# A change to a kernel

A Trainium2 kernel in Tile. Each change is traced through the code before it is run; then its result is given, and at the end why.

## The inputs

From the reference program:

~~~python
D_MODEL = 1024
BATCH = 1
SEQ = 2048
DEPTH = 1
D_MIX = 2 * D_MODEL
D_ATT = D_MIX // 2
ATT_HEAD_DIM = 64
ATT_HEADS = D_ATT // ATT_HEAD_DIM
ATT_STEPS = 128
DILATIONS = (1, 4, 16)
D_SSM = D_MIX - D_ATT
SSM_HEAD_DIM = 64
SSM_HEADS = D_SSM // SSM_HEAD_DIM
SSM_GROUPS = 2
SSM_STATE = 128
CONV_WIDTH = 4
CHUNK = 128
D_CONV = D_SSM + 2 * SSM_GROUPS * SSM_STATE
D_IN_PROJ = 4 * D_ATT + D_SSM + D_CONV + SSM_HEADS
SPLITS = (D_ATT, 2 * D_ATT, 3 * D_ATT, 4 * D_ATT, 4 * D_ATT + D_SSM, 4 * D_ATT + D_SSM + D_CONV)
NORM_EPS = 1e-5
kernel_name = 'hybrid_dilated_attn_ssd_block'
_drawn_inputs = setup_inputs
def setup_inputs(seed: int = 0) -> dict:
    key = jax.random.key(seed)
    ks = jax.random.split(key, 14)
    beta = (8.0 * DEPTH) ** -0.25
    f32 = jnp.float32
    x = jax.random.normal(ks[0], (BATCH, SEQ, D_MODEL), f32)
    col_scale = np.ones((D_IN_PROJ,), np.float32)
    col_scale[2 * D_ATT:3 * D_ATT] = beta
    col_scale[4 * D_ATT + D_SSM:4 * D_ATT + 2 * D_SSM] = beta
    w_in = jax.random.normal(ks[1], (DEPTH, D_MODEL, D_IN_PROJ), f32) * (D_MODEL ** -0.5) * jnp.asarray(col_scale)
    conv_w = jax.random.normal(ks[2], (DEPTH, CONV_WIDTH, D_CONV), f32) * (CONV_WIDTH ** -0.5)
    conv_b = 0.02 * jax.random.normal(ks[3], (DEPTH, D_CONV), f32)
    dt0 = jnp.exp(jax.random.uniform(ks[4], (DEPTH, SSM_HEADS), f32, math.log(1e-3), math.log(1e-1)))
    dt_bias = dt0 + jnp.log(-jnp.expm1(-dt0))
    a_log = jnp.log(jax.random.uniform(ks[5], (DEPTH, SSM_HEADS), f32, 1.0, 16.0))
    d_skip = 1.0 + 0.1 * jax.random.normal(ks[6], (DEPTH, SSM_HEADS), f32)
    att_norm_g = 1.0 + 0.1 * jax.random.normal(ks[7], (DEPTH, D_ATT), f32)
    ssm_norm_g = 1.0 + 0.1 * jax.random.normal(ks[8], (DEPTH, D_SSM), f32)
    w_out = jax.random.normal(ks[9], (DEPTH, D_MIX, D_MODEL), f32) * (D_MIX ** -0.5) * beta
    ln_g = 1.0 + 0.1 * jax.random.normal(ks[10], (DEPTH, D_MODEL), f32)
    ln_b = 0.02 * jax.random.normal(ks[11], (DEPTH, D_MODEL), f32)
    return {'x': x, 'w_in': w_in, 'conv_w': conv_w, 'conv_b': conv_b, 'dt_bias': dt_bias,
            'a_log': a_log, 'd_skip': d_skip, 'att_norm_g': att_norm_g, 'ssm_norm_g': ssm_norm_g,
            'w_out': w_out, 'ln_g': ln_g, 'ln_b': ln_b}
def setup_inputs(seed=0):
    import zlib
    import numpy as np
    out = dict(_drawn_inputs(seed))
    spreads = {}
    factors = {'conv_b': 3.806, 'ln_b': 2.849, 'd_skip': 2.683}
    for name, (base, spread) in spreads.items():
        noise = np.random.default_rng([zlib.crc32(name.encode()), seed]).standard_normal(out[name].shape)
        drawn = base * np.exp(spread * noise) if base else spread * noise
        out[name] = __import__('jax').numpy.asarray(drawn.astype(out[name].dtype))
    for name, factor in factors.items():
        out[name] = (out[name] * factor).astype(out[name].dtype)
    return out
~~~

## The kernel

This version passes the check below. Parts that the changes do not touch are left out, as marked.

~~~python
from contextlib import ExitStack
import numpy as np
import concourse.bass as bass
import concourse.tile as tile
from concourse import mybir
from concourse._compat import with_exitstack
F32 = mybir.dt.float32
F32R = mybir.dt.float32r
AF = mybir.ActivationFunctionType
OP = mybir.AluOpType
PSUM = bass.MemoryType.PSUM
DRAM = bass.MemoryType.DRAM
S = 2048
D = 1024
NR = 16
NJ = 128
# ... lines 17 to 22 left out
def hybrid_layer(ctx, tc, xb, xc, w52, wv, wdt, convw, convb, dtb, alog, dskp, gcol, wout,
# ... lines 24 to 53 left out
    nc.gpsimd.memset(epst, EPS)
    gc = consts.tile([128, 16], F32, name="gc")
    LEFT = ("B11", "T1", "B21", "T2", "B22", "T4", "T3")
    with ExitStack() as c1:
        pp = c1.enter_context(tc.tile_pool(name="pp", bufs=5, space=PSUM))
        ss = c1.enter_context(tc.tile_pool(name="ss", bufs=3, space=PSUM))
        tp = c1.enter_context(tc.tile_pool(name="tp", bufs=1, reuse_waits="tile"))
        T = {}
        def home(nm, x, dt=F32R):
            return tp.tile([128, 4, 512], dt, name=f"T{nm}{x}")
        wp = c1.enter_context(tc.tile_pool(name="wp", bufs=1, reuse_waits="tile"))
        ev = c1.enter_context(tc.tile_pool(name="ev", bufs=6, reuse_waits="tile"))
        late = c1.enter_context(tc.tile_pool(name="late", bufs=1))
        sd, H = None, None
        later, count = {}, [0]
        def after(n, f):
            later.setdefault(count[0] + n, []).append(f)
        def flush():
            while later.get(count[0]):
# ... lines 73 to 96 stand in the diff
                    if "X" in (o, a, b):
                        x, y, z = [v if n == "X" else v[:, 0] for n, v in ((o, x), (a, y), (b, z))]
                    nc.vector.tensor_tensor(x, y, z, op=OP.subtract)
            def split(self, nm, src, ks):
                if ks[0] == 0:
                    T[nm] = [home(nm, x) for x in "hl"]
                for s in self.cut(ks, (src,)):
                    h, l, r = T[nm][0][:, s], T[nm][1][:, s], self.at(src, s)
                    if src == "X":
                        h, l = h[:, 0], l[:, 0]
                    nc.scalar.copy(h, r)
                    nc.vector.tensor_tensor(l, r, h.bitcast(F32), op=OP.subtract)
# ... lines 109 to 119 stand in the diff
                if place:
                    getattr(self, f)(*a, ks, place)
                else:
                    getattr(self, f)(*a, ks)
        def column_load(q, ct0, ct1, queue, part=False):
            def load(nm, ct, h):
                q[nm] = wp.tile([128, 4, 128], F32, name="wr", bufs=7)
                queue.dma_start(q[nm], w52[ct][:, 4 * h:4 * h + 4, :])
            def first():
                if not part:
                    q["S1"] = wp.tile([128, 4, 128], F32, name="wr", bufs=7)
# ... lines 131 to 147 stand in the diff
            def __getitem__(self, i):
                if i not in self.t:
                    if self.wide:
                        self.t[i] = wp.tile([128, 2, 4, 256], F32R, name="w", bufs=3)
                    elif i == 4:
                        self.t[i] = wp.tile([128, 2, 4, 128], F32R, name="w4")
                    else:
                        j, x = (i // 2, i % 2) if i < 4 else (2, i - 5)
                        if j not in self.two:
                            self.two[j] = wp.tile([128, 2, 2, 4, 128], F32R, name="w", bufs=3)
                        self.t[i] = self.two[j][:, x]
                return self.t[i]
# ... lines 160 to 173 stand in the diff
            def third():
                tt("A12", "A12", "A11")
                two(3, "A11")
            return two, [lambda: two(0, "A11"), sums, lambda: two(1, "S1"), lambda: two(2, "A12"),
                         lambda: tt("A11", "S1", "A11"), third,
                         lambda: two(4, "A12"), lambda: two(5, "A22"), lambda: two(6, "A21")]
        def column_reload(W, u, q):
            def step(i):
                t = W[i]
                if i in SUMS:
                    nc.gpsimd.dma_start(t.rearrange("p a k c -> p (a k c)"), d_wc[u, i])
                else:
                    nm = {0: "A11", 2: "A12", 5: "A22"}[i]
                    nc.scalar.copy(t[:, 0], q[nm])
                    nc.gpsimd.tensor_tensor(t[:, 1], q[nm], t[:, 0].bitcast(F32), op=OP.subtract)
            return [lambda i=i: step(i) for i in range(7)]
        def wide_reload(W, s):
            def step(i):
                nc.gpsimd.dma_start(W[i].rearrange("p a k c -> p (a k c)"), d_wv[s, i])
            return [lambda i=i: step(i) for i in range(7)]
        def keep(ps):
            e = ev.tile([128, 512], F32, name="ev")
            nc.scalar.copy(e, ps)
            return e
        def products(W, fin, to=None):
            def mm(ps, i, start=True):
                w, (th, tl) = W[i], T[LEFT[i]]
                for k in range(4):
                    nc.tensor.matmul(ps, w[:, 0, k], th[:, k], start=start and k == 0, stop=False,
                                     skip_group_check=not start)
                    nc.tensor.matmul(ps, w[:, 0, k], tl[:, k], start=False, stop=False,
                                     skip_group_check=not start)
                    nc.tensor.matmul(ps, w[:, 1, k], th[:, k], start=False, stop=(k == 3),
                                     skip_group_check=not start)
            def put(ci, q, a, e, op=OP.add):
                if to:
                    v = lambda x: x.rearrange("p (s j) -> p s j", j=NJ)
                    nc.vector.tensor_tensor(to(ci, q), v(a), v(e), op=op)
                else:
                    nc.vector.tensor_tensor(e, a, e, op=op)
                after(1, lambda: fin(ci, q, e))
            pa, pd, pc, pb = [pp.tile([128, 512], F32, name="pp") for _ in range(4)]
            mm(pa, 0)
            p1 = keep(pa)
            flush()
            mm(pc, 1)
            p5 = keep(pc)
            flush()
            mm(pb, 2)
            put(0, 0, pb, p1)
            flush()
            mm(pa, 3, False)
            u2 = keep(pa)
            flush()
            mm(pc, 4, False)
            put(0, 1, pc, u2)
            flush()
            mm(pd, 5)
            p4 = keep(pd)
            flush()
            mm(pa, 6, False)
            put(1, 1, pa, p5)
            put(1, 0, pa, p4, OP.subtract)
            flush()
        def wide_products(W, fin, ramp=False):
            def mm(ps, i, start=True):
                w, (th, tl) = W[i], T[LEFT[i]]
                order = [(r, k) for r in range(4) for k in range(4)]
                if ramp and i < 4:
                    order.sort(key=lambda x: x[1])
                for r, k in order:
                    o, t = ps[r // 2][:, 256 * (r % 2):256 * (r % 2) + 256], slice(r * NJ, r * NJ + NJ)
                    for j in range(3):
# ... lines 247 to 252 stand in the diff
                    after(1, lambda b=b: fin(ci, q, b, e[b]))
# ... lines 254 to 269 stand in the diff
            mm(pc, 4, False)
            put(0, 1, pc, u2)
            flush()
            pd = [ss.tile([128, 512], F32, name="ss") for _ in range(2)]
            mm(pd, 5)
            p4 = both(pd)
            flush()
            mm(pa, 6, False)
            put(1, 1, pa, p5)
            put(1, 0, pa, p4, OP.subtract)
            flush()
        def fin_v(s, p):
            def f(ci, q, b, e):
                for x in range(2):
                    nc.sync.dma_start(dap(d_v[0], 4 * (8 * p + 4 * q + 2 * b + x) * D + 512 * s + 256 * ci,
                                          [[64 * D, 32], [D, 4], [1, 256]]), e[:, 256 * x:256 * x + 256])
            return f
        def steps_of(p, pool):
            raw = pool.tile([128, 8, 16], F32, name="wd")
            nc.sync.dma_start(raw, wdt)
            wd = pool.tile([128, 8, 32], F32R, name="wdr")
            got = []
            def halves():
# ... lines 293 to 309 stand in the diff
                    for r in range(4):
                        nc.tensor.transpose(ps[:, 128 * x + 32 * r:128 * x + 32 * r + 32],
                                            e[0:32, r * NJ:r * NJ + NJ], ident[0:32, 0:32])
                y = pool.tile([128, 3, 4, 32], F32, name="dt4")
                nc.scalar.copy(y, ps[:, 0:384].rearrange("p (x r c) -> p x r c", x=3, r=4))
                add = lambda o, a, b: nc.vector.tensor_tensor(o, a, b, op=OP.add)
                z = y[:, :, :, 0:16]
                add(z, z, y[:, :, :, 16:32])
                add(z[:, 2], z[:, 2], z[:, 0])
                nc.sync.dma_start(d_dt[:, 8 * p:8 * p + 8].rearrange("p (x r) c -> p x r c", x=2), z[:, 1:3])
            return halves, sums, turn
        def split_w(e, hf, raw, t):
            g = gc[:, e:e + 1]
            nc.scalar.activation(t[:, 0], raw, AF.Copy, scale=g)
            nc.vector.scalar_tensor_tensor(t[:, 1], raw, g, t[:, 0].bitcast(F32), op0=OP.mult, op1=OP.subtract)
            after(2, lambda: nc.gpsimd.dma_start(d_wo[e][:, :, hf * 512:hf * 512 + 512], t.bitcast(F32)))
        def wout_load(pool, j):
            e, hf = j // 2, j % 2
            raw = pool.tile([128, 512], F32, name="woraw", bufs=3)
            nc.scalar.dma_start(raw, wout[e * 128:e * 128 + 128, hf * 512:hf * 512 + 512])
            after(3, lambda: split_w(e, hf, raw, pool.tile([128, 2, 512], F32R, name="wot", bufs=4)))
        def fin_z(p, i):
            def f(ci, q, e):
                nc.scalar.activation(e, e, AF.Silu)
                s = 512 * (2 * p + q)
                nc.sync.dma_start(d_za[i + ci][:, s:s + 512], e)
            return f
        def fin_qk(p, i, to):
            def f(ci, q, e):
                s = 512 * (2 * p + q)
                nc.sync.dma_start(to[i + ci][:, s:s + 512], e)
            return f
        def fin_zs(p, i):
            t = cp.tile([128, 16, 2, 8, 8], F32, name="ez", bufs=1)
            def f(ci, q, e):
                nc.scalar.activation(t[:, :, ci, 4 * q:4 * q + 4].rearrange("p n r j -> p r n j"),
                                     e.rearrange("p (r n j) -> p r n j", r=4, j=8), AF.Silu)
                if (ci, q) == (1, 0):
                    nc.sync.dma_start(dap(d_zs[i // 4], 256 * p + i % 4 * 64,
                                          [[512, 128], [128 * 512, 16], [1, 128]]),
                                      t.rearrange("p n c r j -> p n (c r j)"))
            return f
        def fin_u(i):
            def f(ci, q, e):
                nc.sync.dma_start(d_cu[i + ci][:, q], e)
            return f
        def conv_tile(i, U):
# ... lines 357 to 361 left out
            U.append(u)
        def conv_fin(i, U):
            def f(ci, q, e):
                nc.vector.tensor_copy(U[ci][:, 1 + q, 1:NJ], U[ci][:, 17 + q, 0:NJ - 1])
                if (ci, q) in ((1, 0), (0, 1)):
                    for n, g in conv_steps(U[ci], i + ci):
                        after(n + (3 if i == 10 else 5) * ci, g)
            return f
        def conv_steps(U, i):
            acc, out = {}, []
            def first(c):
                acc[c] = ss.tile([128, 512], F32, name="ss")
                nc.scalar.activation(acc[c], U[:, 4 * c:4 * c + 4, :].rearrange("p s j -> p (s j)"), AF.Copy,
                                     scale=cw[:, i, 0:1])
# ... lines 376 to 378 left out
            def last(c):
                if c == 0:
                    out.append(cp.tile([128, 16, NR, 8], F32, name="co", bufs=1))
# ... lines 382 to 395 left out
            for c in range(4):
                a = 3 * c // 2
                steps.append((a, lambda c=c: first(c)))
                for j in range(1, 4):
                    steps.append((1 + (3 * c + j - 1) // 2, lambda c=c, j=j: tap(c, j)))
                steps.append((2 + (3 * c + 2) // 2, lambda c=c: last(c)))
            return steps
        def decays(dp):
# ... lines 404 to 442 left out
            pc = ss.tile([128, 512], F32, name="ss")
            a2 = adt.rearrange("p n h -> p (n h)")
            nc.tensor.matmul(pc[:, 0:256], tri, a2, start=True, stop=True)
            nc.tensor.matmul(pc[:, 256:512], ones, a2, start=True, stop=True)
            nc.vector.tensor_copy(cs, v3(pc[:, 0:256]))
            nc.vector.tensor_tensor(een, v3(pc[:, 256:496]), cs[:, 0:15], op=OP.subtract)
            nc.scalar.activation(een, een, AF.Exp)
            nc.scalar.activation(dec, v3(pc[:, 256:496]), AF.Exp)
            yield
            pt2 = ss.tile([128, 512], F32, name="ss")
# ... lines 453 to 476 left out
        def ssd1(A):
            n, g, xs, bc, csb = [A[k] for k in ("n", "g", "xs", "bc", "csb")]
            px = ss.tile([128, 512], F32, name="ss")
# ... lines 480 to 483 left out
            A["pb"] = pb = ss.tile([128, 512], F32, name="ss")
            nc.tensor.transpose(pb[:, 0:128], bc[:, 0, :], ident)
            nc.tensor.matmul(pb[:, 128:256], bc[:, 0, :], bc[:, 1, :], start=True, stop=True)
            if n < 15:
                A["bs"] = bs = [sd.tile([128, 128], F32R, name=f"bs{p}", bufs=b) for p, b in (("h", 2), ("l", 1))]
                nc.scalar.copy(bs[0], pb[:, 0:128])
# ... lines 490 to 495 left out
        def ssd2(A):
            n, g, csb, mt, pb = [A[k] for k in ("n", "g", "csb", "mt", "pb")]
            nc.scalar.activation(mt, mt, AF.Exp, scale=-1.0)
            nc.vector.tensor_tensor(pb[:, 256:384], pb[:, 128:256], tri, op=OP.mult)
            if n < 15:
                nc.vector.tensor_tensor(A["bs"][1], pb[:, 0:128], A["bs"][0].bitcast(F32), op=OP.subtract)
            nc.vector.tensor_tensor(mt, mt, pb[:, 256:384][:, None, :].to_broadcast([128, 8, 128]), op=OP.mult)
            if n < 15:
                A["xds"] = xds = [sd.tile([128, 512], F32R, name=f"xde{p}") for p in "hl"]
                nc.scalar.copy(xds[0], A["xde"])
                nc.gpsimd.tensor_tensor(xds[1], A["xde"], xds[0].bitcast(F32), op=OP.subtract)
# ... lines 507 to 516 left out
        def ssd4(A):
            n, g, xdt, mt, xd = [A[k] for k in ("n", "g", "xdt", "mt", "xd")]
            if n:
                po = ss.tile([128, 512], F32, name="ss")
# ... lines 521 to 527 left out
            pd = ss.tile([128, 512], F32, name="ss")
# ... lines 529 to 537 left out
        def ssd5(A):
            n, g, xd, zt = [A[k] for k in ("n", "g", "xd", "zt")]
            if n < 15:
                bs, xds = A["bs"], A["xds"]
                pst = ss.tile([128, 512], F32, name="ss")
                for i, (a, b) in enumerate(((0, 0), (0, 1), (1, 0))):
# ... lines 544 to 561 left out
        layout = [Slots(x[0] == "v") for _, x in jobs]
        units = [(n, g) for n in range(16) for g in range(2)]
        spots = [7 * 26 + 2 + 4 * i if i < 13 else 7 * 36 + 4 * (i - 13) for i in range(32)]
        SSD, U2, Un, Q = {}, None, None, {}
        def ssd_plan():
# ... lines 567 to 570 left out
            def load(i):
                SSD[i] = ssd_load(*units[i])
            for i, at in enumerate(spots):
                n0 = at - count[0]
                after(max(n0 - 6, 0 if i else 1), lambda i=i: load(i))
                after(n0 - 3, lambda i=i: ssd_decay(SSD[i]))
                for d, f in ((0, ssd1), (1, ssd2), (2, ssd3), (3, ssd4), (4, ssd5)):
                    after(n0 + d, lambda i=i, f=f: f(SSD[i]))
        def keep_wide(s):
            return lambda i, t: nc.sync.dma_start(d_wv[s, i], t.rearrange("p a k c -> p (a k c)").bitcast(F32))
        def keep_sums(u):
            def f(i, t):
                if u is not None and i in SUMS:
                    nc.sync.dma_start(d_wc[u, i], t.rearrange("p a k c -> p (a k c)").bitcast(F32))
            return f
        def ask(m, n, queue):
            if m + n >= len(jobs):
                return
# ... lines 589 to 600 stand in the diff
        def prepare(m):
            ph, (kind, i) = jobs[m + 1]
            wide_now = jobs[m][1][0] == "v"
            W, q = layout[m + 1], Q.setdefault(m + 1, {})
            if kind == "v":
                if ph == 1 and i == 1:
# ... lines 607 to 641 stand in the diff
            nc.sync.dma_start(tri, cst[:, 128:256])
            cw = late.tile([128, 12, 4], F32, name="cw")
            nc.sync.dma_start(cw, convw)
            cb = late.tile([128, 12], F32, name="cb")
            nc.sync.dma_start(cb, convb)
            dsk = late.tile([128, 8], F32, name="dsk")
            nc.sync.dma_start(dsk, dskp)
            dts = late.tile([128, 16, 16], F32, name="dts")
# ... lines 650 to 662 stand in the diff
            for t, f in zip((3, 5, 6), dt):
                after(t, f)
            for j in range(16):
                later.setdefault(95 + 4 * j, []).append(lambda j=j: copy_v(0, j))
                later.setdefault(254 + 5 * j, []).append(lambda j=j: copy_v(1, j))
            for j in range(32):
                later.setdefault(8 + 27 * j // 16, []).append(lambda j=j: wout_load(wo, j))
            for m, (ph, (kind, i)) in enumerate(jobs):
                p = ph % 2
                if m + 1 < len(jobs):
# ... lines 673 to 681 stand in the diff
                if kind == "v":
                    if m == 11:
                        dt = steps_of(1, vr)
                        for t, f in zip((1, 5, 6), dt):
                            after(t, f)
                        dps = decays(vr)
                    if m == 12:
                        for t in (1, 2, 3, 3, 4, 4, 5, 5, 6):
                            after(t, lambda: next(dps, None))
                    wide_products(layout[m], fin_v(i, p), m == 0)
                else:
                    if 13 < m + 1 < len(jobs) and jobs[m + 1][1][0] == "c":
                        Un = [None]
                        after(6, lambda i=jobs[m + 1][1][1], U=Un: (U.clear(), conv_tile(i, U)))
                    to = None
                    if kind == "c" and p == 0:
                        fin = fin_u(i)
                    elif kind == "c":
                        U, U2 = U2 or [], None
                        if not U:
                            after(0, lambda i=i, U=U: conv_tile(i, U))
                        after(5, lambda i=i, U=U: conv_tile(i + 1, U))
                        to = lambda ci, q, U=U: U[ci][:, 5 + q:19:4, :]
                        fin = conv_fin(i, U)
                    elif kind == "s":
                        fin = fin_zs(p, i)
                    elif kind == "z":
# ... lines 709 to 711 left out
                    if m == 25:
                        after(5, ssd_plan)
# ... lines 714 to 718 left out
                if m == 10:
                    sub.close()
                    cps.close()
                    vr = sub.enter_context(tc.tile_pool(name="vr2", bufs=1, side="right", reuse_waits="tile"))
                if m == 12:
                    sub.close()
                    cp = cps.enter_context(tc.tile_pool(name="cpb", bufs=1, side="right", reuse_waits="tile"))
            while any(later.values()):
                flush()
    with ExitStack() as c2:
        qk = [c2.enter_context(tc.tile_pool(name=f"qk{i}", bufs=1, side="right", reuse_waits="tile")) for i in range(2)]
        stp = c2.enter_context(tc.tile_pool(name="stp", bufs=2, side="right", reuse_waits="tile"))
        cm_ = c2.enter_context(tc.tile_pool(name="cm", bufs=1, side="right", reuse_waits="tile"))
        psN = c2.enter_context(tc.tile_pool(name="psN", bufs=1, space=PSUM, reuse_waits="tile"))
        io = c2.enter_context(tc.tile_pool(name="io", bufs=1, reuse_waits="tile"))
        psS = c2.enter_context(tc.tile_pool(name="psS", bufs=4, space=PSUM, reuse_waits="tile"))
        psT = c2.enter_context(tc.tile_pool(name="psT", bufs=2, space=PSUM, reuse_waits="tile"))
# ... lines 736 to 745 left out
        def load_tab(A, d, queue=nc.sync):
# ... lines 747 to 749 left out
            queue.dma_start(tb, tabs[2 * pr:2 * pr + 2, :, c0:c0 + tb.shape[2]].rearrange("h p c -> p h c"))
# ... lines 751 to 759 left out
        def stat(A, k, d, h, blk):
            kh = 2 * k + h
            if d == 0:
                c = kh * 16 + blk
            elif d == 1:
                c = 64 + blk // 4 * 16 + kh * 4 + blk % 4
            else:
                c = 128 + kh * 16 + blk
            return A["st"][:, c:c + 1]
        def first(d, qd, b):
            return d == 0 or qd == 0 and (d == 1 or b == 0)
        def permute(A, d):
            src, t = A["q"][0], io.tile([128, 16, 128], F32, name="ex", bufs=3)
            A["q"][d] = t
            for i in range(4):
                if d == 1:
                    for a in range(2):
                        nc.gpsimd.tensor_copy(
                            t.rearrange("p (n b) (a s j) -> p b a n s j", b=4, a=2, s=4)[:, i, a],
                            src.rearrange("p (b s) (n a j) -> p b a n s j", b=4, n=4, a=2)[:, i, a])
                else:
                    nc.gpsimd.tensor_copy(
                        t.rearrange("p n (a r j) -> p n a r j", a=2, j=4)[:, 4 * i:4 * i + 4],
                        src.rearrange("p r (n a j) -> p n a r j", a=2, j=4)[:, 4 * i:4 * i + 4])
        def cols(d, qd, half, i):
            w = 128 if first(d, qd, 2 * i + half) else 192
            return slice(384 - w, 384) if i else slice(0, w)
        def keys(A, d, qd, bq, h, a):
            k, f = A["k"][64 * h:64 * h + 64], first(d, qd, bq)
# ... lines 789 to 821 left out
        def warm(A):
            ps = psT.tile([128, 512], F32, name="T")
            x = A["k"]
            for n in range(2):
                nc.tensor.matmul(ps, x[:, 0, :], x[:, 4:8, :].rearrange("p r j -> p (r j)"), start=True, stop=True)
        def transposes(d, qd, half, P):
            tp = psT.tile([128, 2, 2, 128], F32, name="T")
# ... lines 829 to 833 left out
            new = [i for i in range(2) if not first(d, qd, 2 * i + half)]
            if not new:
                return pt, None
            tc_ = psT.tile([128, 2, 2, 128], F32, name="T")
            for h in range(2):
                nc.tensor.transpose(tc_[:, 0, h], P[:, h, 128:256], ident)
            pc = io.tile([128, 2, 128], F32, name="PC", bufs=2)
            rows = slice(64 * new[0], 128)
            nc.vector.tensor_copy(pc[rows], tc_[rows, 0])
            return pt, pc
        def values(A, d, qd, half, pts):
            pt, pc = pts
            if half == 0:
                if qd == 0:
                    A["num"].append(cm_.tile([128, NR, NJ], F32, name="num", bufs=6))
                A["N"] = [psN.tile([128, 512], F32, name=f"N{i}") for i in range(2)]
            num, v, vs = A["num"][d], A["v"][d], A["vs"].get(d)
            at = lambda bq: 4 * bq + qd if d == 1 else 4 * qd + bq
            out = lambda i, h, lo, hi: A["N"][i][64 * h:64 * h + 64, 128 * half + lo:128 * half + hi]
            def mm(o, l, r, start):
                nc.tensor.matmul(o, l, r, start=start, stop=True, skip_group_check=True)
            for i in range(2):
                m = at(2 * i + half)
                if first(d, qd, 2 * i + half):
                    for h in range(2):
                        mm(out(i, h, 0, 128), v[:, m, 64 * h:64 * h + 64], pt[:, h, i], half == 0)
                    continue
                for a in range(2):
                    for h in range(2):
                        w = (v, vs)[a != i][:, m - (a == i == 0 or a != i), 64 * h:64 * h + 64]
                        mm(out(i, h, 64 * a, 64 * a + 64), w, pt[:, h, i, 64 * a:64 * a + 64], half == 0 and a == 0)
            for a in range(2):
                for i in range(2):
                    m, rows = at(2 * i + half), slice(64 * i, 64 * i + 64)
                    if first(d, qd, 2 * i + half):
                        continue
                    for h in range(2):
                        w = v[rows, m - i] if a == i else vs[rows, m - 2 * i]
                        mm(out(i, h, 64 * a, 64 * a + 64), w[:, 64 * h:64 * h + 64],
                           pc[rows, h, 64 * a:64 * a + 64], False)
            if half == 1:
                for i in range(2):
                    nm = A["N"][i][:, 0:256]
                    if d == 0:
                        nc.scalar.copy(f2(num[:, 4 * qd + 2 * i:4 * qd + 2 * i + 2, :]), nm)
                    elif d == 1:
                        o = num.rearrange("p (b s) (n a j) -> p n b a s j", b=4, a=2, j=16)[:, qd, 2 * i:2 * i + 2]
                        nc.scalar.copy(o, nm.rearrange("p (b a s j) -> p b a s j", b=2, a=2, s=4))
                    else:
                        j = 8 * (4 * qd + 2 * i)
                        nc.scalar.copy(num[:, :, j:j + 16].rearrange("p r (n j) -> p n r j", j=4),
                                       nm.rearrange("p (n r j) -> p n r j", r=16, j=4))
        def statistics(A, part):
            pr, st, dst = A["pr"], A["st"], d_st[A["pr"]]
            w = (128, 64)[part]
            ps = psT.tile([128, 512], F32, name="T")
            nc.tensor.transpose(ps[0:w, 0:128], st[:, 128 * part:128 * part + w], ident)
            t = cm_.tile([128, 128], F32, name="sT", bufs=1)
            rows, j = ((slice(64, 128), 16), (slice(0, 64), 4))[part]
            if part == 0:
                nc.scalar.copy(t[0:64], ps[0:64, 0:128])
            nc.scalar.copy(t[rows].rearrange("p (r a j) -> p a r j", a=2, j=j),
                           ps[rows, 0:128].rearrange("p (a r j) -> p a r j", a=2, j=j))
# ... lines 897 to 901 left out
            else:
                for kh in range(4):
                    nc.sync.dma_start(dap(dst, (8 + kh) * S, [[8, 16], [128, 16], [1, 8]]),
                                      t[16 * kh:16 * kh + 16].rearrange("b (r j) -> b r j", j=8))
# ... lines 906 to 908 left out
        def weights(A, part):
            m_, s_ = A["cm"][:, :, 0], A["cm"][:, :, 1]
            if part == 0:
                mm = A["mm"] = cm_.tile([128, 32], F32, name="mm")
                nc.vector.tensor_tensor(mm, m_[:, 0], m_[:, 1], op=OP.min)
# ... lines 914 to 917 left out
            mm = A["mm"]
# ... lines 919 to 924 left out
        def combine(A, k):
# ... lines 926 to 942 left out
            elif last:
                for i in range(4):
                    u7.append(io.tile([128, 2, 2, 128], F32, name="PT", bufs=4).rearrange("p a b t -> p (a b) t"))
# ... lines 946 to 956 left out
        W, SP, u7, free, os_ = {}, {}, [], [], []
        def big(name, dt=F32R):
            pool, n = ring[name]
            return f2(pool.tile([128, NR, NJ], dt, name=name.split("_")[0], bufs=n))
# ... lines 961 to 969 left out
        def fetch_raw(n, br, u=None):
            u = raw[n, br] = (row() if u is None else u).rearrange("p (c t) -> p c t", t=128)
            queue = nc.gpsimd if (n, br) in ((3, 1), (0, 0), (1, 0)) else nc.sync
# ... lines 973 to 977 left out
        def split(n, br, cs=slice(0, 8), parts=(0, 1)):
# ... lines 979 to 1002 left out
        def product(n, br, hf):
# ... lines 1004 to 1008 left out
            ps = pool.tile([128, 512], F32, name=name)
# ... lines 1010 to 1051 left out
        STEPS = {(0, 0, 0): (None, "v", 0, 2), (0, 0, 1): (None, "vs", 0, 2), (1, 0, 0): (0, "q", 1),
# ... lines 1053 to 1061 left out
        with tc.manual_schedule(engines={E.PE, E.DVE, E.Activation, E.Pool}):
            for i in range(len(todo) + TA + 1):
# ... lines 1064 to 1085 left out
                if i > TA:
# ... lines 1087 to 1093 left out
                    at = d, qd, half
# ... lines 1095 to 1121 left out
                    if at == (2, 0, 0):
                        zt7 = cm_.tile([128, NR, NJ], F32, name="num", bufs=6)
                        nc.gpsimd.dma_start(f2(zt7), d_za[7])
                        X = big("ex", F32)
# ... lines 1126 to 1148 left out
            for i, (k, hf) in enumerate(items):
                n, br = ops[k]
                ps = product(n, br, hf)
# ... lines 1152 to 1250 left out
def kernel(**inputs):
# ... lines 1252 to 1255 left out
    args = [nc.dram_tensor(n, a.shape, mybir.dt.from_np(a.dtype), kind="ExternalInput").ap()
            for n, a in arrays.items()]
    args.append(nc.dram_tensor("out_0_dram", (S, D), F32, kind="ExternalOutput").ap())
# ... lines 1259 to 1261 left out
    got = r.results[0]["out_0_dram"]
    return np.ascontiguousarray(got.reshape(16, 16, 8, 1024)[:, RR].transpose(0, 2, 1, 3).reshape(1, S, 1024))
~~~

## The check

Each version is built for the chip and then run in the instruction-level simulator with its race detector on. The run must end, and the outputs must be finite and agree with the reference within bounds. A version can fail by a data race, a semaphore race, a deadlock, NaN or inf, wrong values, a read of memory that it has not written, or a refusal by the build. The simulator fills memory that was never written with NaN and refuses most reads of bytes that still belong to an earlier tile. Tile gives a tile its slot at its first write; tiles of one tag take their slots in the order in which the code first writes them, while other ready work may be reordered; a deadlock over slots is found when the kernel is built. The race detector takes semaphore waits and drains, with what follows from them, as order. Queue order serves between TensorE's matmuls and transposes, except in the row-tile case below; on another engine it does not order a compute instruction's write after an earlier compute instruction's read, whatever the distance. It also counts as data races, when nothing orders them, two engines on one PSUM bank and 32-partition quadrant, reads included; two matmuls from different row tiles of one tiling mode into one bank and quadrant; and two Pool instructions in which different Q7 cores both read or both write the same 16 partitions, the cores being counted from each operand's start partition. A wait on an engine's compute instruction covers its earlier compute instructions. Most reads of SBUF or PSUM bytes last written under another tensor's name are refused, padding included.

## Change 1, to the kernel above

~~~diff
--- before.py
+++ after.py
@@ -73,24 +73,25 @@
                 later[count[0]].pop(0)()
             count[0] += 1
         class Tokens:
-            def __init__(self, p):
+            def __init__(self, p, place=("T2", "h")):
                 self.p, self.r = p, {}
-            def load(self, n, queue, cuts=1):
-                src = xb[self.p, (0, 1, 3, 2)[n]]
-                if n == 0:
-                    self.r["X"] = x = [wp.tile([128, 512], F32, name="wr", bufs=7) for _ in range(4)]
-                    for k in range(4):
-                        queue.dma_start(x[k], src[:, 512 * k:512 * k + 512])
-                    return
-                nm, at, y = (("R12", "B21", "l"), ("R22", "T4", "l"), ("R21", "T4", "h"))[n - 1]
-                t = self.r[nm] = home(at, y, F32)
-                w = 4 // cuts
-                for c in range(cuts):
-                    queue.dma_start(t[:, w * c:w * c + w].rearrange("p k t -> p (k t)"), src[:, 512 * w * c:512 * w * (c + 1)])
+                self.place = {"R11": ("T1", "l"), "R22": place, "R21": ("T4", "h")}
+            BLOCK = {"R11": 0, "R12": 1, "R21": 2, "R22": 3}
+            def load(self, nm, queue, ks=(0, 1, 2, 3), n=4):
+                src = xb[self.p, self.BLOCK[nm]]
+                if nm == "R12":
+                    n = 1
+                    if ks[0] == 0:
+                        self.r["X"] = [wp.tile([128, 512], F32, name="wr", bufs=7) for _ in range(4)]
+                elif ks[0] == 0:
+                    self.r[nm] = home(*self.place[nm], F32)
+                for k in ks[::n]:
+                    t = self.r["X"][k] if nm == "R12" else self.r[nm][:, k:k + n].rearrange("p k t -> p (k t)")
+                    queue.dma_start(t, src[:, 512 * k:512 * (k + n)])
             def at(self, nm, s):
                 return self.r["X"][s.start] if nm == "X" else self.r[nm][:, s]
             def minus(self, o, a, b, ks, place=None):
-                if place and o not in self.r:
+                if place and ks[0] == 0:
                     self.r[o] = home(*place, F32)
                 for s in self.cut(ks, (o, a, b)):
                     x, y, z = [self.at(n, s) if n == "X" else self.at(n, s) for n in (o, a, b)]
@@ -109,11 +110,12 @@
             @staticmethod
             def cut(ks, names):
                 n = 1 if "X" in names else 2
-                return [slice(k, k + n) for k in ks[::n]]
-            STEPS = (("split", "B11", "X"), ("minus", "X", "R12", "X"), ("split", "T1", "X"),
-                     ("minus", "T2", "R22", "X", ("B22", "l")), ("minus", "X", "R22", "R12"), ("split", "B21", "R21"),
-                     ("minus", "T4", "T2", "R21", ("T3", "l")), ("split", "T2", "T2"), ("split", "B22", "R22"),
-                     ("split", "T4", "T4"), ("split", "T3", "X"))
+                return [slice(k, k + min(n, len(ks))) for k in ks[::n]]
+            STEPS = {"B11": ("split", "B11", "R11"), "T1r": ("minus", "T1", "X", "R11", ("B22", "l")),
+                     "T1": ("split", "T1", "T1"), "T2r": ("minus", "T2", "R22", "T1", ("T4", "l")),
+                     "T3r": ("minus", "X", "R22", "X"), "B21": ("split", "B21", "R21"), "B22": ("split", "B22", "R22"),
+                     "T2": ("split", "T2", "T2"), "T4r": ("minus", "T4", "T2", "R21", ("T3", "l")),
+                     "T4": ("split", "T4", "T4"), "T3": ("split", "T3", "X")}
             def step(self, n, ks=(0, 1, 2, 3)):
                 f, *a = self.STEPS[n]
                 place = a.pop() if isinstance(a[-1], tuple) else None
@@ -131,17 +133,15 @@
                 load("A11", ct0, 0)
             steps = [first, lambda: load("A12", ct0, 1), lambda: load("A22", ct1, 1)]
             return steps if part else steps + [lambda: load("A21", ct1, 0)]
-        def wide_load(q, s, queue, pool, cuts=1):
-            def load(nm, ci, kh):
-                q[nm] = pool.tile([128, 4, 256], F32, name=nm) if nm != "A12" else wp.tile([128, 4, 256], F32, name="w4")
-                n = 4 // cuts
-                for c in range(cuts):
-                    queue.dma_start(q[nm][:, n * c:n * c + n].rearrange("p k c -> p (k c)"),
-                                    wv[s, ci, kh][:, 256 * n * c:256 * n * (c + 1)])
-            def first():
-                q["S1"] = pool.tile([128, 4, 256], F32, name="S1")
-                load("A11", 0, 0)
-            return [first, lambda: load("A21", 1, 0), lambda: load("A22", 1, 1), lambda: load("A12", 0, 1)]
+        def wide_load(q, s, pool):
+            def load(nm, queue, ks=(0, 1, 2, 3)):
+                ci, kh = int(nm[1]) - 1, int(nm[2]) - 1
+                if ks[0] == 0:
+                    q[nm] = pool.tile([128, 4, 256], F32, name=nm) if nm != "A12" else wp.tile([128, 4, 256], F32, name="w4")
+                a, b = ks[0], ks[-1] + 1
+                queue.dma_start(q[nm][:, a:b].rearrange("p k c -> p (k c)"), wv[s, ci, kh][:, 256 * a:256 * b])
+            q["S1"] = pool.tile([128, 4, 256], F32, name="S1")
+            return load
         class Slots:
             def __init__(self, wide):
                 self.wide, self.t, self.two = wide, {}, {}
@@ -160,14 +160,13 @@
         SUMS = (1, 3, 4, 6)
         def column_side(W, q, save):
             tt = lambda o, a, b, op=OP.subtract: nc.vector.tensor_tensor(q[o], q[a], q[b], op=op)
-            def two(i, nm, cuts=1):
-                n = 4 // cuts
-                for c in range(cuts):
-                    s = slice(n * c, n * c + n)
-                    h, l, r = W[i][:, 0, s], W[i][:, 1, s], q[nm][:, s]
-                    nc.scalar.copy(h, r)
-                    nc.gpsimd.tensor_tensor(l, r, h.bitcast(F32), op=OP.subtract)
-                save(i, W[i])
+            def two(i, nm, ks=(0, 1, 2, 3)):
+                s = slice(ks[0], ks[-1] + 1)
+                h, l, r = W[i][:, 0, s], W[i][:, 1, s], q[nm][:, s]
+                nc.scalar.copy(h, r)
+                nc.gpsimd.tensor_tensor(l, r, h.bitcast(F32), op=OP.subtract)
+                if ks[-1] == 3:
+                    save(i, W[i])
             def sums():
                 tt("S1", "A21", "A22", OP.add)
                 tt("A21", "A11", "A21")
@@ -247,6 +246,7 @@
                         nc.tensor.matmul(o, (th, tl)[j == 1][:, k, t], w[:, int(j == 2), k],
                                          start=start and r % 2 == k == j == 0, stop=(k == 3 and j == 2),
                                          skip_group_check=True)
+                return ps
             def put(ci, q, a, e, op=OP.add):
                 for b in range(2):
                     nc.vector.tensor_tensor(e[b], a[b], e[b], op=op)
@@ -254,16 +254,17 @@
             both = lambda ps: [keep(x) for x in ps]
             t = [pp.tile([128, 512], F32, name="pp") for _ in range(4)]
             pa, pc = t[0::2], t[1::2]
-            mm(pa, 0)
-            p1 = both(pa)
+            def first():
+                p5.extend(both(mm(pc, 1)))
+                flush()
+            def second():
+                put(0, 0, mm([ss.tile([128, 512], F32, name="ss") for _ in range(2)], 2), p1)
+                flush()
+            p5 = []
+            p1 = both(mm(pa, 0))
             flush()
-            mm(pc, 1)
-            p5 = both(pc)
-            flush()
-            pb = [ss.tile([128, 512], F32, name="ss") for _ in range(2)]
-            mm(pb, 2)
-            put(0, 0, pb, p1)
-            flush()
+            for f in (second, first) if ramp else (first, second):
+                f()
             mm(pa, 3, False)
             u2 = both(pa)
             flush()
@@ -293,17 +294,16 @@
                 nc.scalar.copy(wd[:, :, 0:16], raw)
                 nc.vector.tensor_tensor(wd[:, :, 16:32], raw, wd[:, :, 0:16].bitcast(F32), op=OP.subtract)
             def sums():
-                for pair in (("B11", "B21"), ("T1", "B22")):
-                    ps = ss.tile([128, 512], F32, name="ss")
-                    for a, nm in enumerate(pair):
-                        for k in range(4):
-                            for j, w in ((0, 32), (1, 16)):
-                                nc.tensor.matmul(ps[0:w, :], wd[:, k + 4 * a, 0:w], T[nm][j][:, k],
-                                                 start=(a == k == j == 0), stop=(k == 3 and j == 1), skip_group_check=True)
-                        if a or nm == "B11":
-                            e = ev.tile([128, 512], F32, name="ev")
-                            nc.scalar.copy(e[0:32], ps[0:32])
-                            got.append(e)
+                ps = [ss.tile([128, 512], F32, name="ss") for _ in range(2)]
+                e = [ev.tile([128, 512], F32, name="ev") for _ in range(3)]
+                for c, a, nm, x in ((0, 0, "B11", 0), (1, 0, "T1", None), (1, 1, "B22", 2), (0, 1, "B21", 1)):
+                    for k in range(4):
+                        for j, w in ((0, 32), (1, 16)):
+                            nc.tensor.matmul(ps[c][0:w, :], wd[:, k + 4 * a, 0:w], T[nm][j][:, k],
+                                             start=(a == k == j == 0), stop=(k == 3 and j == 1), skip_group_check=True)
+                    if x is not None:
+                        nc.scalar.copy(e[x][0:32], ps[c][0:32])
+                got.extend(e)
             def turn():
                 ps = ss.tile([128, 512], F32, name="ss")
                 for x, e in enumerate(got):
@@ -589,12 +589,13 @@
             ph, (kind, i) = jobs[m + n]
             if kind == "v":
                 if n == 1 and ph == 1 and i == 1:
-                    for t, f in zip((0, 0, 1, 1), wide_load(Q.setdefault(m + 1, {}), i, queue, vr)):
-                        after(t, f)
+                    f = wide_load(Q.setdefault(m + 1, {}), i, vr)
+                    for t, nm in ((0, "A11"), (0, "A21"), (1, "A22"), (1, "A12")):
+                        after(t, lambda nm=nm: f(nm, queue))
                 return
             if n == 1 and m:
                 return
-            times = ((0, 0, 5, 5), (6, 7, 8, 8))[n - 1] if m == 0 else (5, 6, 7) if m == 35 else (3, 4, 6, 7)
+            times = ((0, 0, 4, 4), (6, 7, 8, 8))[n - 1] if m == 0 else (5, 6, 7) if m == 35 else (3, 4, 6, 7)
             ct = base[kind] + i
             for t, f in zip(times, column_load(Q.setdefault(m + n, {}), ct, ct + 1, queue, ph == 2)):
                 after(t, f)
@@ -607,35 +608,46 @@
                     two, fs = column_side(W, q, keep_wide(1))
                     times = (4, 4, 5, 6, 6, 7, 8, 9, 10)
                 else:
-                    fs, times = wide_reload(W, i), (1, 3, 6, 7, 8, 9, 10)
+                    fs, times = wide_reload(W, i), (2, 4, 6, 7, 8, 9, 10)
             elif ph == 2:
                 fs = column_reload(W, rest.index((kind, i)), q)
                 times = (4, 4, 5, 5, 6, 6, 7) if wide_now else (1, 2, 3, 4, 5, 7, 8)
             else:
                 u = rest.index((kind, i)) if ph == 1 and (kind, i) in rest else None
                 two, fs = column_side(W, q, keep_sums(u))
-                times = (4, 6, 6, 6, 6, 7, 7, 8, 9) if wide_now else (1, 2 + (m == 1), 3 + (m == 1), 3, 4, 5, 6, 7, 8)
+                times = (4, 5, 5, 6, 6, 7, 7, 8, 9) if wide_now else (1, 2 + (m == 1), 3 + (m == 1), 3, 4, 5, 6, 7, 8)
             for t, f in zip(times, fs):
                 after(t, f)
         E = mybir.EngineType
         cps, sub = ExitStack(), ExitStack()
         cp = cps.enter_context(tc.tile_pool(name="cpa", bufs=1, side="right", reuse_waits="tile"))
         with tc.manual_schedule(engines={E.PE, E.DVE, E.Activation, E.Pool}):
-            tok = Tokens(0)
+            tok = Tokens(0, ("T3", "h"))
             Q[0] = {}
             vr = sub.enter_context(tc.tile_pool(name="vr", bufs=1, side="right", reuse_waits="tile"))
-            loads = wide_load(Q[0], 0, nc.sync, vr)
-            wide_load(Q[0], 0, nc.sync, vr, 2)[0]()
-            tok.load(0, nc.sync)
-            tok.load(1, nc.sync, 2)
-            loads[1]()
-            loads[2]()
-            tok.load(2, nc.sync, 2)
-            loads[3]()
-            tok.load(3, nc.sync, 2)
+            load = wide_load(Q[0], 0, vr)
             two, wsteps = column_side(layout[0], Q[0], keep_wide(0))
-            two(0, "A11", 2)
-            tok.step(0)
+            load("A11", nc.sync, (0, 1))
+            tok.load("R11", nc.sync, (0,), 1)
+            tok.load("R11", nc.sync, (1,), 1)
+            load("A11", nc.sync, (2, 3))
+            tok.load("R11", nc.sync, (2,), 1)
+            tok.load("R11", nc.sync, (3,), 1)
+            two(0, "A11", (0, 1))
+            load("A12", nc.scalar)
+            tok.step("B11", (0,))
+            tok.load("R21", nc.scalar, (0, 1), 2)
+            tok.step("B11", (1,))
+            tok.load("R21", nc.scalar, (2, 3), 2)
+            two(0, "A11", (2, 3))
+            tok.step("B11", (2,))
+            load("A21", nc.scalar)
+            tok.step("B11", (3,))
+            load("A22", nc.scalar)
+            tok.load("R12", nc.sync)
+            tok.load("R22", nc.sync, n=2)
+            two(2, "A12")
+            tok.step("B21")
             nc.sync.dma_start(ident, cst[:, 0:128])
             nc.sync.dma_start(gc, gcol)
             tri = late.tile([128, 128], F32, name="tri")
@@ -650,13 +662,14 @@
             cs = late.tile([128, 16, 16], F32, name="cs")
             een = late.tile([128, 15, 16], F32, name="een")
             dec = late.tile([128, 15, 16], F32, name="dec")
-            for n in (1, 2):
-                tok.step(n)
-            for n in (1, 2, 4, 3):
+            for n in (1, 4, 2):
                 wsteps[n]()
-            for t, ns in enumerate(((3, 4, 5, 6), (7,), (8,), (9,), (10,))):
+            tok.step("T1r")
+            tok.step("T1")
+            after(0, lambda: tok.step("T2r"))
+            for t, ns in enumerate((("T2",), ("B22", "T3r"), ("T4r", "T4"), ("T3",))):
                 for n in ns:
-                    after(t, lambda n=n: tok.step(n))
+                    after(t + 1, lambda n=n: tok.step(n))
             for t in range(4):
                 after(t, wsteps[5 + t])
             dt = steps_of(0, vr)
@@ -673,9 +686,10 @@
                     prepare(m)
                     if jobs[m + 1][0] != ph:
                         tok = Tokens(jobs[m + 1][0] % 2)
-                        for t, n in zip((0, 3, 5, 5), range(4)):
-                            after(t, lambda n=n, k=tok: k.load(n, nc.gpsimd))
-                        for t, n in ((3, 0), (5, 1), (6, 2), (6, 3), (6, 4), (7, 5), (7, 6), (8, 7), (9, 8), (10, 9), (11, 10)):
+                        for t, nm in ((0, "R12"), (1, "R11"), (3, "R22"), (5, "R21")):
+                            after(t, lambda nm=nm, k=tok: k.load(nm, nc.gpsimd))
+                        for t, n in ((3, "B11"), (4, "T1r"), (5, "T1"), (6, "T2r"), (6, "T3r"), (7, "B21"), (7, "B22"),
+                                     (8, "T2"), (9, "T4r"), (9, "T4"), (10, "T3")):
                             after(t, lambda n=n, k=tok: k.step(n))
                 ask(m, 1, nc.scalar)
                 ask(m, 2, nc.scalar)
~~~

### Trace

1. Hunks in order.
 - `Tokens`: blocks named R11, R12, R21, R22. R12 now sits in the four "wr" tiles (`X`), R11 in T1l, R21 in T4h, R22 in `place`.
 - `cut`/`STEPS`: partial `ks`, named steps, new scratch homes (T1 raw in B22l, T2 raw in T4l), with T4 raw in T3l as before.
 - `wide_load`: returns `load`. `two`: takes `ks`, saves on the last one.
 - `wide_products`: with `ramp` the order is mm0, mm2, mm1.
 - `steps_of.sums`: two "ss" banks open together, three "ev" tiles.
 - `ask`/`prepare`: flush times move. Prologue and phase-change schedules are rewritten.

2. Algebra. "T1r" gives X − R11 = R12 − R11. "T2r" gives R22 − T1. "T3r" gives R22 − X into X, after "T1r" has read R12. "T4r" gives T2 − R21. With LEFT these are the Winograd operands. `BLOCK` agrees with the old `(0, 1, 3, 2)[n]`. In `wide_load`, "A21" gives ci=1, kh=0 and "A12" gives 0, 1, as before.

3. Partial slices. `step("B11",(0,))`: `cut` gives `slice(0, 0+min(2,1))`, and only ks[0]==0 makes the homes. Trips 1, 2 and 3 fill the rest, each from an R11 chunk loaded earlier. `load("A11", ..., (2, 3))` copies columns 512:1024 into k=2:4. `two(0,...,(2,3))` ends with ks[-1]==3, so `save` sees both halves. `n=2` for R22 gives k=0, 2, all four blocks. No byte is read unwritten here.

4. Are the bufs=1 homes safe in job 0, with R22 in T3h? R11 (T1l) is read by B11 and T1r before split T1 rewrites T1l. T1 raw (B22l) is read by T1 and T2r (flush 0) before B22 (flush 2). T2 raw (T4l) is read by T2 (flush 1) and T4r (flush 3) before T4. R21 (T4h) is read by B21 and T4r before T4. R22 (T3h) is read by T2r, B22 and T3r before T3 (flush 4). T4 raw (T3l) is read by T4 at flush 3. No reader of an old tile is emitted after its successor's first write, which would have been the slot deadlock.

5. Do operands exist when multiplied? In job 0, mm0 and mm2 use B11/W0 and B21/W2, made in the prologue, and mm1 uses T1/W1, also made there. T2 is made at flush 1 and W3 at flush 0 for mm3; B22 at flush 2 and W4 at flush 1 for mm4; T4 at flush 3 and W5 at flush 2 for mm5; T3 at flush 4 and W6 at flush 3 for mm6. All precede their use.

6. "w" has 3 slots. First writes are W0, W2, W1, then W3 at flush 0 (W0 used by mm0), W4 at flush 1 (W2 used by mm2, which ramp puts first), W5 at flush 2 (W1), W6 at flush 3 (W3). Job 1's first pair at flush 4 needs W4's slot, and mm4 has been issued. The early `two(2, "A12")` and the ramp order match. A raw A11 is read by `two(0)` and `sums` before `wsteps[4]` overwrites it; A12 is split before `third` changes it.

7. "wr" has 7 slots. X takes 4, job 1's A11 and A12 bring 6 at flush 0. A22 and A21 now load at flush 4: A22 takes slot 7 and A21 needs an X tile. Is T3 before it? T3 is appended to `later[4]` in the prologue and the loads by `ask` in the job loop, so T3's Activation copies and DVE subtractions come first. S1 at flush 5 takes another X slot. Job 2's A22/A21 at offset 8 find S1 (last read at 6) and A11 (read by `third` at 7) released.

8. Ramp accumulation. pa gets mm0, mm3, mm6; pc gets mm1, mm4; mm2 goes to its own "ss" banks. `put(0, 0, ...)` uses p1 and mm2's result, neither dependent on mm1. `p5` is bound before either function runs, and `mm` now returns `ps`. The start flag is still on each bank's first matmul. Numerically the order is neutral.

9. `sums`. ps[0]: B11, copied to e[0], later B21 with start=False. ps[1]: T1 then B22. The Trainium skill says `first_mm` clears its whole bank in the written quadrants; T1's start lies in a different bank from B11's sum, so nothing is cleared. e[0], e[1], e[2] keep their old meanings. "ss" has 3 slots: pd holds two, ps[0] the third, and ps[1] takes a pd slot after the earlier `both(pd)`. That is sound.

10. "ev" has 6 slots. At flush 5, p5, u2 and p4 hold six. Could three more tiles lock up? The first two copies take u2's slots, freed by sync DMAs after DVE's put. The third takes p5's or p4's, freed after mm6 and its put. PE's B21 matmuls wait only for e[0], mm6 follows them and waits for no third copy, and `turn`, which needs it, is emitted after mm6. `turn`'s sync store is emitted before p5's store, but sync is outside the manual engines, so ready work may pass it. The earlier code had the same three tiles at the same flush; only which copy is third differs, and no PE work before mm6 depends on it.

11. Phase change, R22 in T2h. R11 into T1l at 1, after mm1. R22 into T2h at 3, after mm3. B11 at 3. T1 raw into B22l at 4, after mm4. R21 into T4h at 5, after mm5. T2 raw into T4l at 6. B21 and B22 at 7, T2 at 8 (T2r, T3r and B22 have read R22), T4r into T3l at 9 after the old mm6, T3 at 10. In the next job mm1 finds T1 (5), mm2 B21 (7), mm3 T2 (8), mm4 B22 (7), mm5 T4 (9), mm6 T3 (10). X is freed at 10 instead of 11.

12. Remaining. In `ask`, `f` is captured late, but that branch returns before `f` is reassigned. `vr` is vr2 at m=11. Wide reload at 2 and 4 follows mm1 and mm3 of a column job, later than before, hence safe. Operands are legal: gpsimd touches only SBUF, and DMAs stay in SBUF and DRAM. No new tags appear, so space is unchanged. The jobs list is left out; its phase boundaries rest on the code that stands.

13. The riskiest new access is A21's load at flush 4 into an X slot, closed by T3 coming first in `later[4]`; next is T2 split over R22 in T2h, closed by (6, "T2r"), (6, "T3r"), (7, "B22") before (8, "T2"). No fault was found. The forecast is a pass, with slot pressure in hidden jobs the residual risk.

Verdict before the run: it passes the check (chance of passing: 84 in 100).

### Result

The version passed the check. It also gave the right result on a Trainium2 chip.

## Why change 1 passed

A near version deadlocked:

~~~text
DeadlockException: Deadlock detected!
Tile TT2h_371 (needed by I-373, InstTensorCopy from kernel.py::108) is waiting for a slot of tag 'TT2h' (without tag= or offset=, a tile's tag is its name) of pool 'tp' (bufs=1); all of that tag's slots are held by TT2h_202.
If the tiles on a line above must be live at the same time, raise bufs= for their tag or give some of them another tag.
  line 1273, in kernel: with tile.TileContext(nc, **OPTS) as tc:
~~~

From that version to this one:

~~~diff
--- before.py
+++ after.py
@@ -74,8 +74,8 @@
             count[0] += 1
         class Tokens:
-            def __init__(self, p):
+            def __init__(self, p, place=("T2", "h")):
                 self.p, self.r = p, {}
+                self.place = {"R11": ("T1", "l"), "R22": place, "R21": ("T4", "h")}
             BLOCK = {"R11": 0, "R12": 1, "R21": 2, "R22": 3}
-            PLACE = {"R11": ("T1", "l"), "R22": ("T2", "h"), "R21": ("T4", "h")}
             def load(self, nm, queue, ks=(0, 1, 2, 3), n=4):
                 src = xb[self.p, self.BLOCK[nm]]
@@ -85,5 +85,5 @@
                         self.r["X"] = [wp.tile([128, 512], F32, name="wr", bufs=7) for _ in range(4)]
                 elif ks[0] == 0:
-                    self.r[nm] = home(*self.PLACE[nm], F32)
+                    self.r[nm] = home(*self.place[nm], F32)
                 for k in ks[::n]:
                     t = self.r["X"][k] if nm == "R12" else self.r[nm][:, k:k + n].rearrange("p k t -> p (k t)")
@@ -623,5 +623,5 @@
         cp = cps.enter_context(tc.tile_pool(name="cpa", bufs=1, side="right", reuse_waits="tile"))
         with tc.manual_schedule(engines={E.PE, E.DVE, E.Activation, E.Pool}):
-            tok = Tokens(0)
+            tok = Tokens(0, ("T3", "h"))
             Q[0] = {}
             vr = sub.enter_context(tc.tile_pool(name="vr", bufs=1, side="right", reuse_waits="tile"))
~~~

The easiest place to break was the single slot of tag `TT2h` in pool `tp` (`bufs=1`) during job 0. Three steps read `R22`: "T2r" at flush 0, then "B22" and "T3r" at flush 2. But `(("T2",), ("B22", "T3r"), ("T4r", "T4"), ("T3",))` with `after(t + 1, ...)` runs `split("T2", "T2")` at flush 1, and that split first writes a new `T2h`.

The near version kept `R22` in `T2h` for every phase. The split's `nc.scalar.copy(h, r)` (likely the message's I-373) then needed the slot held by TT2h_202 (likely `R22`). The remaining readers of that tile come later in the manually scheduled order, and among them B22's own scalar copy sits behind the blocked copy on the same engine. That is a cycle, found at build time.

`tok = Tokens(0, ("T3", "h"))` moves job 0's `R22` to `T3h`, whose next writer is "T3" at flush 4, after all three readers. At later phase changes the default `("T2", "h")` is safe: `(6, "T2r")`, `(6, "T3r")` and `(7, "B22")` precede `(8, "T2")`.

The deciding rule is that in a manual order a reused slot's next first write must not be placed ahead of a reader of the old tile on the same engine, since the slot cannot come free until that reader has run. It comes from the tag, `bufs=1` and manual order in the code, and from the message.

The trace in hindsight. Step 4 decided it: it placed `R22` in T3h, listed "T2r, B22 and T3r before T3 (flush 4)", and named the slot deadlock as the danger; step 11 did the same for T2h at the phase changes. The build and run settle the slot doubts of steps 7 and 10 over "wr" and "ev". The jobs list, which step 12 names as left out, was taken on trust. Step 13 ranked A21's load as riskiest, while the near version's run shows `R22`'s home breaking first.

To carry over. When a schedule of loads and splits that share `bufs=1` tiles is reordered, list for each borrowed slot every remaining reader and check that all are emitted before the slot's next first write, separately for the prologue and for the steady phase change.
